# A change to a kernel

A Trainium2 kernel in raw Bass. Each change is traced through the code before it is run; then its result is given, and at the end why.

## The inputs

From the reference program:

~~~python
D_MODEL = 1024
BATCH = 1
SEQ = 1024
DEPTH = 1
CHUNK = 64
MIX_WIDTH = D_MODEL
POOL_WIDTH = MIX_WIDTH // 2
POOL_WINDOWS = (2, 4, 8, 16)
POOL_GROUPS = len(POOL_WINDOWS)
POOL_GROUP_DIM = POOL_WIDTH // POOL_GROUPS
HGRN_WIDTH = MIX_WIDTH - POOL_WIDTH
HGRN_EXPAND = 128
HGRN_HEADS = HGRN_WIDTH // HGRN_EXPAND
HGRN_DK = HGRN_EXPAND
HGRN_DV = HGRN_WIDTH // HGRN_HEADS
IN_COLS = POOL_WIDTH + 4 * HGRN_WIDTH
D_FF = 2816
CONV_WIDTH = 3
LN_EPS = 1e-5
RMS_EPS = 1e-6
ALPHA = (2.0 * DEPTH) ** 0.25
BETA = (8.0 * DEPTH) ** -0.25
_first_inputs = first_inputs
_narrow_inputs = first_inputs
MIX_WIDTH_2 = D_MODEL
ATTN_WIDTH = MIX_WIDTH_2 // 2
CONV_WIDTH_2 = MIX_WIDTH_2 - ATTN_WIDTH
HEAD_DIM = 64
N_ATTN_HEADS = ATTN_WIDTH // HEAD_DIM
N_CONV_GROUPS = CONV_WIDTH_2 // HEAD_DIM
CONV_KERNEL = 31
D_FF_2 = 4 * D_MODEL
Q_BLOCK = 128
EPS = 1e-6
IN_COLS_2 = 3 * ATTN_WIDTH + 2 * CONV_WIDTH_2 + N_ATTN_HEADS
_first_inputs_2 = second_inputs
CTX_LEN = 256
G_A = 4
def setup_inputs(seed=0):
    out = dict(first_inputs(seed))
    for name, value in second_inputs(seed + 1).items():
        if name != "x":
            out[name + "_2"] = value
    for name, value in third_inputs(seed + 2).items():
        if name != "x":
            out[name + "_3"] = value
    return out
def setup_inputs(seed=0):
    import zlib
    import numpy as np
    out = dict(_drawn_inputs(seed))
    spreads = {}
    factors = {}
    for name, (base, spread) in spreads.items():
        noise = np.random.default_rng([zlib.crc32(name.encode()), seed]).standard_normal(out[name].shape)
        drawn = base * np.exp(spread * noise) if base else spread * noise
        out[name] = __import__('jax').numpy.asarray(drawn.astype(out[name].dtype))
    for name, factor in factors.items():
        out[name] = (out[name] * factor).astype(out[name].dtype)
    return out
~~~

## The kernel

This version passes the check below. Parts that the changes do not touch are left out, as marked.

~~~python
from contextlib import ExitStack, contextmanager
import numpy as np
import concourse.bass as bass
from concourse import mybir
from concourse.alu_op_type import AluOpType as ALU
ACT = mybir.ActivationFunctionType
F32 = mybir.dt.float32
F32R = mybir.dt.float32r
AX_X = mybir.AxisListType.X
ds = bass.ds
P = 128
D = 1024
T = 1024
KT = D // P
HALF = 512
# ... lines 16 to 21 left out
CTX = 256
# ... lines 23 to 40 left out
class Core:
    def __init__(self, nc, ctx, inputs, out):
        self.nc, self.inp, self.out = nc, inputs, out
        def sb(name, shape, dt=F32):
            return ctx.enter_context(nc.sbuf_tensor(name, shape, dt))
# ... lines 46 to 49 left out
        self.X = over("residual", 0, [P, KT, T])
        self.H = over("gemm_input", 8, [P, KT, T])
        self.M = over("mixer", 16, [P, 20, T])
        self.T = over("scratch", 36, [P, 4, T])
        self.W = over("weight_slots", 40, [P, 4, SLAB])
        self.XR = over("residual_r", 0, [P, KT, T], F32R)
        self.HR = over("gemm_input_r", 8, [P, KT, T], F32R)
# ... lines 57 to 59 left out
        self.PW = over("pairs", 36, [P, 12, T])
        self.PWR = over("pairs_r", 36, [P, 12, T], F32R)
# ... lines 62 to 72 left out
        self.ones_d = sb("ones_d", [P, P])
# ... lines 74 to 80 left out
        self.gate_bias = sb("gate_bias", [P, 8])
        self.gate_tmp = sb("v_rstd", [P, 8])
        self.row_par = sb("row_params", [P, 4])
        self.logit_rows, self.max_in = self.rows[64:68, 0:T], self.rows[96:100, 0:T]
# ... lines 85 to 94 stand in the diff
        return self.par[:, at + j:at + j + n]
    def mask(self, level):
        return self.masks[:, level:level + 1, :].to_broadcast([P, NC_, P])
    @contextmanager
    def stage(self, *names):
        nc = self.nc
        self.stages += 1
        sems = [nc.alloc_semaphore(name=f"{n}_{self.stages}") for n in names]
# ... lines 103 to 120 left out
    def load_pair(self, sp, slot, dst, name, i):
        src = self.inp[name][i * P:(i + 1) * P, :].rearrange("p (a n) -> p a n", n=T)
        sp.dma_start(dst, src).then_inc(self.landed[slot], 16)
# ... lines 124 to 151 left out
def block1_mix(c, prefetch):
    M, H, PS, S = c.M, c.H, c.PS, c.small
    V = M[:, 16:20, :].rearrange("p a (b n) -> p (a b) n", n=HALF)
    halves = [slice(n * HALF, (n + 1) * HALF) for n in range(2)]
# ... lines 156 to 158 left out
    Wl, E = [c.T[:, 0, :], c.T[:, 1, :]], [c.T[:, 2, :], c.T[:, 3, :]]
# ... lines 160 to 187 left out
    before = {what: rounds[i - 2] if i >= 2 else None for i, what in enumerate(rounds)}
# ... lines 189 to 194 left out
    with c.stage("products", "drained", "hi_ready", "lo_ready", "w_hi", "w_lo", "pieces", "masks_set", "bounds", "exps", "chain",
# ... lines 196 to 243 left out
        def _(pe):
            def bank_free(what):
                if free_at[what]:
                    pe.wait_ge(drained, free_at[what])
            def unit(p, n, ks=range(KT), x_waits=False):
                if ks[0] == 0:
                    pe.wait_ge(w_lo, p + 1)
                    bank_free((p, n))
                for k in ks:
                    w = [c.WR[:, 2 * (p % 2) + x, k * P:(k + 1) * P] for x in range(2)]
                    out = PS[:, bank[p, n], :]
                    if x_waits:
                        pe.wait_ge(lo_ready, n * KT + k + 1)
                    pe.matmul(out, w[0], c.HR[:, k, halves[n]], start=k == 0, stop=False)
                    pe.matmul(out, w[0], c.XR[:, k, halves[n]], start=False, stop=False)
                    mm = pe.matmul(out, w[1], c.HR[:, k, halves[n]], start=False, stop=k == KT - 1)
                if ks[-1] == KT - 1:
                    mm.then_inc(products, 1)
# ... lines 262 to 284 left out
            def pair_free(what):
                prev = before[what]
# ... lines 287 to 377 left out
        def _(act):
            def drain(p, n, how):
                act.wait_ge(products, at[p, n])
                act.activation(target[p][:, halves[n]], PS[:, bank[p, n], :], how).then_inc(drained, 1)
# ... lines 382 to 385 left out
            def drain_pooled(count):
                for _ in range(count):
# ... lines 388 to 390 left out
                    act.activation(H[:, g, halves[n]], PS[:, bank[what], :], ACT.Identity,
                                   scale=c.vec("pool_scale", g)).then_inc(drained, 1)
# ... lines 393 to 512 left out
        def _(dve):
# ... lines 514 to 546 left out
            def sums(h):
                dve.wait_ge(logf, h + 1)
                dve.wait_ge(keys_ready, h + 1)
                dve.tensor_tensor_scan(bb(h), reset, lagged[h % 2], 0.0, ALU.mult, ALU.add).then_inc(summed, 1)
# ... lines 551 to 645 left out
            for h in range(4):
# ... lines 647 to 684 left out
                else:
                    dve.wait_ge(products, at[fill[-1]])
                    for g in range(3):
                        gate(g)
                if h == 3:
                    low_mix(range(0, 4))
                    dve.wait_ge(weight_hi, 1)
                    dve.tensor_tensor(c.PWR[:, 4, :], c.PW[:, 4, :], c.PWR[:, 5, :].bitcast(F32), ALU.subtract).then_inc(weight_lo, 1)
                    low_mix(range(4, 7))
                normalize(h)
            gate(3)
    for slot in range(2):
# ... lines 697 to 703 stand in the diff
        self.s = {name: s.get(name + f"_{n}") for name in NORM_SEMS}
# ... lines 705 to 711 stand in the diff
        self.acc0, self.mean0 = sum(4 if b.whole else 7 for b in of), len(of)
        self.split0 = 8 * sum(b.kind != "x" for b in before)
        self.half = slice(n * HALF, (n + 1) * HALF)
        self.acc = self.rstd = c.norm_half(n)
        mean, total = banks or (n, 2 + n)
        self.mean_bank, self.sum_bank = c.PS[:, mean, :], c.PS[:, total, :]
    def wait(self, eng, name, value):
        if name not in self.carried:
            eng.wait_ge(self.s[name], value)
    def x(self, k):
        return self.c.X[:, k, self.half]
    def work(self, k):
        return (self.c.X if self.kind in ("x", "both") else self.c.H)[:, k, self.half]
    def hi(self, k):
        return (self.c.XR if self.kind == "next" else self.c.MR)[:, k, self.half]
    def sq(self, k):
        if self.squares_in is not None:
            return self.squares_in[:, k // 2, (k % 2) * HALF:(k % 2 + 1) * HALF]
        return self.c.norm_half(2 + k)
# ... lines 731 to 737 stand in the diff
            dve.wait_ge(before.s["sums_done"], before.q + 1)
        dve.tensor_tensor(self.sq(2 * j), self.x(2 * j), self.x(2 * j + 1), ALU.add).then_inc(self.s["acc"], 1)
    def whole_mean(self, pe):
        for j in range(4):
            pe.wait_ge(self.s["acc"], self.acc0 + j + 1)
            mm = pe.matmul(self.mean_bank, self.c.ones_d[:, :], self.sq(2 * j), start=j == 0, stop=j == 3)
        mm.then_inc(self.s["mean_done"], 1)
    def sums(self, pe):
        for j in range(4):
            if j >= self.paired:
                pe.wait_ge(self.s["paired"], 4 * self.q + j + 1 - self.paired)
            mm = pe.matmul(self.sum_bank, self.c.ones_d[:, :], self.sq(2 * j), start=j == 0, stop=j == 3)
        mm.then_inc(self.s["sums_done"], 1)
    def add(self, eng, k, ready=None):
        if self.centred and k:
            if ready is not None:
                eng.wait_ge(*ready)
            if k >= 2:
                eng.wait_ge(self.s["acc"], self.acc0 + k - 1)
            eng.tensor_tensor(self.acc, self.x(0) if k == 1 else self.acc, self.x(k), ALU.add).then_inc(self.s["acc"], 1)
    def centre(self, dve, ks=range(KT)):
        if self.centred:
            if ks[0] == 0:
                self.wait(dve, "mean_done", self.mean0 + 1)
            for k in ks:
                dve.tensor_tensor(self.work(k), self.x(k), self.mean_bank, ALU.subtract).then_inc(self.s["centred"], 1)
    def pairs(self, eng, js=range(4)):
        for j in js:
            self.wait(eng, "squared", 8 * self.q + 2 * j + 2)
            eng.tensor_tensor(self.sq(2 * j), self.sq(2 * j), self.sq(2 * j + 1), ALU.add).then_inc(self.s["paired"], 1)
    def scale(self, dve, k):
        if k == 0:
            self.wait(dve, "rstd_ready", self.q + 1)
        if self.centred and not self.lean:
            dve.tensor_tensor(self.work(k), self.work(k), self.rstd, ALU.mult).then_inc(self.s["scaled"], 1)
        else:
            dve.scalar_tensor_tensor(out=self.work(k), in0=self.work(k) if self.centred else self.x(k), scalar=self.g(k),
                                     in1=self.rstd, op0=ALU.mult, op1=ALU.mult).then_inc(self.s["scaled"], 1)
    def low(self, dve, k):
        if self.centred and not self.lean:
            dve.wait_ge(self.s["applied"], self.applied0 + k + 1)
        else:
            dve.wait_ge(self.s["scaled"], 8 * self.q + k + 1)
        dve.wait_ge(self.s["hi_ready"], self.split0 + k + 1)
        if self.lean:
            dve.scalar_tensor_tensor(out=self.c.HR[:, k, self.half], in0=self.work(k), scalar=self.b(k),
                                     in1=self.hi(k).bitcast(F32), op0=ALU.add, op1=ALU.subtract).then_inc(self.s["lo_ready"], 1)
            return
        dve.tensor_tensor(self.c.HR[:, k, self.half], self.work(k), self.hi(k).bitcast(F32),
                          ALU.subtract).then_inc(self.s["lo_ready"], 1)
    def scale_low(self, dve, lag, between=None):
        for k in range(KT + lag):
            if k < KT:
                self.scale(dve, k)
# ... lines 792 to 795 left out
    def squares(self, act, ks=range(KT)):
        if self.prev is not None and ks[0] == 0:
            act.wait_ge(self.prev.s["sums_done"], self.prev.q + 1)
        for k in ks:
            if self.centred:
                act.wait_ge(self.s["centred"], self.full0 + k + 1)
# ... lines 802 to 807 stand in the diff
        act.activation(self.rstd, self.sum_bank, ACT.Ln, bias=self.eps).then_inc(self.s["logs"], 1)
        act.wait_ge(self.s["logs"], self.q + 1)
        act.activation(self.rstd, self.rstd, ACT.Exp, scale=-0.5).then_inc(self.s["rstd_ready"], 1)
    def apply(self, act, ks=range(KT)):
        for k in ks:
            hi = self.hi(k)
            if self.spilled is not None and k % 4 == 0:
                act.wait_ge(self.spilled[k // 4], 16)
            if self.centred or self.kind != "x":
                act.wait_ge(self.s["scaled"], 8 * self.q + k + 1)
            if not self.centred:
                if self.kind != "x":
                    act.activation(hi, self.work(k), ACT.Copy).then_inc(self.s["hi_ready"], 1)
                continue
            if self.lean:
                act.activation(hi, self.work(k), ACT.Identity, bias=self.b(k)).then_inc(self.s["hi_ready"], 1)
                continue
            if self.kind != "x":
                act.activation(hi, self.work(k), ACT.Identity, scale=self.g(k), bias=self.b(k)).then_inc(self.s["hi_ready"], 1)
                act.wait_ge(self.s["hi_ready"], self.split0 + k + 1)
            act.activation(self.work(k), self.work(k), ACT.Identity, scale=self.g(k),
                           bias=self.b(k)).then_inc(self.s["applied"], 1)
SIDE_SEMS = ("cond_ready", "ctx_in", "ctx_out", "ctx_mean", "ctx_centred", "ctx_sq", "ctx_sums", "ctx_log", "ctx_rstd",
             "ctx_scaled", "ada_a", "ada_b", "gemv", "summed", "ada_kept", "ada_step")
class ContextSide:
    FIRST, GROUPS, BOTH = 3, 12, 4
    def __init__(self, c):
        flat = lambda a: a.rearrange("p a b -> p (a b)")
        ctx = lambda a: flat(a).rearrange("p (k n) -> p k n", n=CTX)
        self.c = c
        self.x, self.sq = ctx(c.norm_tiles[0]), ctx(c.norm_tiles[1][:, 0:2, :])
        self.rstd = c.norm_tiles[1][:, 2, 0:CTX]
        self.part = [a.rearrange("p a (b n) -> p (a b) n", n=HALF) for a in (c.norm_tiles[0], c.norm_tiles[1][:, 0:2, :])]
        self.acc = [c.norm_tiles[1][:, 2, 0:HALF], c.norm_tiles[1][:, 2, HALF:]]
# ... lines 842 to 884 left out
NORM_SEMS = ("acc", "mean_done", "centred", "squared", "paired", "sums_done", "logs", "rstd_ready", "scaled", "hi_ready",
# ... lines 886 to 891 left out
def chain_stage(c, w_out, up, down, N, first, last, mix_scale=None, mix_gate=None, conv=False, bias=None, gate=None, alpha=None,
                x_affine=None, mix_src=None, prefetch=(), store=None, side=None, follow=None, lead=None):
    KD = 1 if conv else 2
    E = N - 1
    X, PS = c.X, c.PS
# ... lines 897 to 900 left out
    halves = [slice(n * HALF, (n + 1) * HALF) for n in range(2)]
    two = len(first) == 2
    mix_src = mix_src or (lambda k: c.H[:, k, :])
    units = [(0, 0), (1, 0), (0, 1), (1, 1)] + [(ch, n) for ch in range(2, E - 1) for n in range(2)]
# ... lines 905 to 907 left out
    half_at = counted(units)
    downs = [(ch, n) for ch in range(E - 1) for n in range(2)] + [(E, 0), (E, 1)]
    down_at = counted([(ch, n, m) for ch, n in downs for m in range(KT)])
# ... lines 911 to 940 left out
    unused = () if conv else ("tail_kept", "padded", "zeroed", "tap_done", "conv_done", "gelu_done", "prod_done")
    names = tuple(name for name in CHAIN_SEMS if name not in unused) + tuple(f"{name}_{n}" for name in NORM_SEMS for n in range(2))
    c.follow_at = seen[0]
    if side is not None:
        names += SIDE_SEMS
# ... lines 946 to 952 stand in the diff
            side.s = s
        if attention:
            lead.s = s
        (split_hi, split_ready, mix_hi, mix_lo, wo_done, wo_drained, x_scaled, up_done, up_drained, tail_kept, padded, zeroed,
         tap_done, conv_done, gelu_done, prod_done, hid_hi, hid_sq, hid_ready, down_done, down_drained) = [s.get(name) for name in CHAIN_SEMS]
        A, prev = [[], []], None
        for n in range(2):
            for spec in first:
                prev = HalfNorm(c, s, n, spec, A[n], prev, lambda k, n=n: (wo_drained, 8 * n + k + 1))
                A[n].append(prev)
        B, F = [], None
        for n in range(2):
            spread = dict(banks=(0, 0), squares_in=c.M[:, 12:16, :]) if follow is not None and n and not conv else {}
            prev = HalfNorm(c, s, n, last, A[n], prev, lambda k, n=n: (down_drained, down_at[E, n, k]), **spread)
            B.append(prev)
            if follow is not None and n == 0:
                F = HalfNorm(c, s, 0, follow, A[0] + [prev], prev,
                             lambda k, b=prev: (b.s["applied"], b.applied0 + k + 1))
        @block.sync
        def _(sp):
            def load_down(ch):
                if conv:
                    sp.dma_start(tiles_of("down", ch)[0], c.inp[down][ch * P:(ch + 1) * P, :]).then_inc(c.landed[2 + ch % 2], 16)
# ... lines 976 to 990 left out
            for ch in range(2, N):
# ... lines 992 to 996 left out
                if side is not None and ch == 4:
                    sp.wait_ge(s["ctx_scaled"], 1)
                    side.load(sp, 0, 0)
                    sp.dma_start(c.ctx_norm.rearrange("p (k n) -> p k n", n=CTX), side.sq).then_inc(s["ctx_out"], 16)
# ... lines 1001 to 1007 left out
                if conv:
                    sp.wait_ge(down_done, down_at[ch - 2, 1, 7])
                    load_down(ch)
                else:
# ... lines 1012 to 1014 left out
                    sp.wait_ge(down_done, down_at[ch - 2, 1, 7])
                    load_down(ch - 1)
            if side is not None:
                sp.wait_ge(up_done, up_at[E, 1, 1])
                sp.dma_start(c.PW[:, 8:10, :], c.ctx_norm.rearrange("p (a n) -> p a n", n=T)).then_inc(c.ctx_landed, 16)
                sp.wait_ge(c.ctx_landed, 16)
            if follow is not None and conv:
                sp.wait_ge(up_done, up_at[E - 1, 1, 1])
                c.load_pair(sp, 0, c.PW[:, 4:8:2, :], "w_in_2", 0)
                sp.wait_ge(up_done, up_at[E, 1, 1])
                c.load_pair(sp, 1, c.PW[:, 8:12:2, :], "w_in_2", 1)
                c.load_pair(sp, 2, c.M[:, 12:16:2, :], "w_in_2", 2)
# ... lines 1027 to 1034 stand in the diff
                sp.dma_start(c.spill[:, :, halves[0]], X[:, :, halves[0]]).then_inc(s["spilled"], 16)
                sp.wait_ge(s["spilled"], 16)
            if prefetch:
                sp.wait_ge(down_done, 8 * len(downs))
                prefetch_after(c, sp, None, 0, prefetch)
            if store is not None:
                for n in range(2):
                    for e in range(2):
                        sp.wait_ge(B[n].s["applied"], B[n].applied0 + 4 * e + 4)
                        sp.dma_start(c.out[:, 4 * e:4 * e + 4, halves[n]],
                                     X[:, 4 * e:4 * e + 4, halves[n]]).then_inc(store[2 * n + e], 16)
# ... lines 1046 to 1048 left out
        def _(pe):
            def mix_waits(n):
                return {k: (mix_lo, left_at[n, k]) for k in range(KT) if (n, k) in left_at}
            def unit(out, w_lo, w_hi, n, ready=None, middle=None):
                for k in range(KT):
                    if middle is not None and k == KT // 2:
                        middle(pe)
                    at = slice(k * P, (k + 1) * P)
                    if ready is not None and k in ready:
                        pe.wait_ge(*ready[k])
                    pe.matmul(out, w_hi[:, at], c.MR[:, k, halves[n]], start=k == 0, stop=False)
                    pe.matmul(out, w_hi[:, at], c.HR[:, k, halves[n]], start=False, stop=False)
                    mm = pe.matmul(out, w_lo[:, at], c.MR[:, k, halves[n]], start=False, stop=k == KT - 1)
                return mm
            def mix_unit(n, m, middle=None):
# ... lines 1064 to 1068 left out
                _, w_lo, w_hi = mix_tiles(m)
                unit(PS[:, 4 + idx % 4, :], w_lo, w_hi, n, mix_waits(n) if m == 0 else None, middle).then_inc(wo_done, 1)
            def up_unit(ch, n, m, middle=None):
# ... lines 1072 to 1078 left out
                _, w_lo, w_hi = tiles_of("up", ch)
                norm = A[n][-1]
                unit(PS[:, 2 * m + n, :], w_lo[:, m, :], w_hi[:, m, :], n,
                     {k: (norm.s["lo_ready"], norm.split0 + 1 + k) for k in range(KT)} if ch == 0 and m == 0 else None, middle).then_inc(up_done, 1)
            def down_half(ch, n, ms=range(KT)):
                pe.wait_ge(split_ready, split_at["down", ch])
                pe.wait_ge(hid_ready, hid_at[ch, n, KD - 1])
                _, w_lo, w_hi = tiles_of("down", ch)
# ... lines 1087 to 1098 left out
            def down_last(n, ms):
                for ch in (E - 1, E):
                    pe.wait_ge(split_ready, split_at["down", ch])
                    pe.wait_ge(hid_ready, hid_at[ch, n, KD - 1])
                    _, w_lo, w_hi = tiles_of("down", ch)
# ... lines 1104 to 1218 left out
        def _(act):
# ... lines 1220 to 1227 left out
            def round_slab(kind, ch):
                slot = ch % 2 if kind == "up" else down_slot[ch]
                act.wait_ge(c.landed[slot], landed_at[kind, ch])
                src, _, hi = tiles_of(kind, ch)
                act.activation(hi, src, ACT.Copy).then_inc(split_hi, 1)
# ... lines 1233 to 1262 left out
            def affine(n):
                norm = A[n][1]
                for k in range(KT):
                    act.wait_ge(norm.s["centred"], norm.full0 + k + 1)
                    act.activation(X[:, k, halves[n]], X[:, k, halves[n]], ACT.Identity, scale=x_affine[0],
                                   bias=x_affine[1](k)).then_inc(x_scaled, 1)
# ... lines 1269 to 1353 left out
            for ch in range(2, E - 1 if conv else E):
# ... lines 1355 to 1367 left out
                else:
# ... lines 1369 to 1378 left out
                    if side is not None and ch == 2:
                        act.preload_act_table_set("natural_log_exp_and_others")
                        act.wait_ge(s["ctx_centred"], 1)
                        act.activation(side.sq, side.x, ACT.Square).then_inc(s["ctx_sq"], 1)
                        act.wait_ge(s["ctx_sums"], 1)
                        act.activation(side.rstd, PS[:, 1, 0:CTX], ACT.Ln, bias=c.ln_eps[:, :]).then_inc(s["ctx_log"], 1)
                        act.wait_ge(s["ctx_log"], 1)
                        act.activation(side.rstd, side.rstd, ACT.Exp, scale=-0.5).then_inc(s["ctx_rstd"], 1)
                    if side is not None and side.group(ch) is not None:
                        side.keep(act, side.group(ch))
            if conv:
# ... lines 1390 to 1401 left out
                round_slab("down", E)
# ... lines 1403 to 1405 left out
                B[0].squares(act)
                gelu(E - 1, 1)
                round_hidden(E - 1, 1)
# ... lines 1409 to 1414 stand in the diff
                for k in range(KT):
                    B[0].apply(act, range(k, k + 1))
                    F.squares(act, range(k, k + 1))
                return
            round_slab("down", E - 1)
            evacuate(E, 0, 0)
            evacuate(E, 0, 1)
            round_slab("down", E)
            if follow is not None:
                B[0].squares(act)
# ... lines 1425 to 1428 left out
            if follow is not None:
# ... lines 1430 to 1432 left out
                B[1].squares(act, range(2, 7))
                F.root(act)
                B[1].squares(act, range(7, 8))
            else:
                for n in range(2):
                    B[n].squares(act)
                    B[n].root(act)
                    B[n].apply(act)
        if follow is not None and conv:
            @block.gpsimd
            def _(pool):
# ... lines 1444 to 1452 stand in the diff
                B[0].pairs(pool)
                for k in range(1, KT):
                    F.add(pool, k, (B[0].s["scaled"], 8 * B[0].q + 8))
                B[1].pairs(pool, range(0, 1))
                F.pairs(pool)
                B[1].pairs(pool, range(1, 3))
        @block.vector
        def _(dve):
            def split_mix_pair(m):
                dve.wait_ge(split_hi, split_at["mix", m])
                src, lo, hi = mix_tiles(m)
                dve.tensor_tensor(lo, src, hi.bitcast(F32), ALU.subtract).then_inc(split_ready, 1)
# ... lines 1465 to 1469 left out
            def split_slab(kind, ch):
                dve.wait_ge(split_hi, split_at[kind, ch])
                src, lo, hi = tiles_of(kind, ch)
                dve.tensor_tensor(lo, src, hi.bitcast(F32), ALU.subtract).then_inc(split_ready, 1)
# ... lines 1474 to 1510 left out
            def drain(ch, n, m, norm=None):
                x, ps = X[:, m, halves[n]], PS[:, 4 + m % 4, :]
                at = down_at[ch, n, m]
                dve.wait_ge(down_done, at)
                if ch >= 1:
                    dve.wait_ge(down_drained, down_at[ch - 1 if ch < E else E - 2, n, m])
                elif x_affine is not None:
                    dve.wait_ge(x_scaled, 8 * n + m + 1)
                if ch == 0 and alpha is not None:
                    dve.scalar_tensor_tensor(out=x, in0=x, scalar=alpha, in1=ps, op0=ALU.mult,
                                             op1=ALU.add).then_inc(down_drained, 1)
                elif gate is not None:
                    dve.scalar_tensor_tensor(out=x, in0=ps, scalar=gate(m), in1=x, op0=ALU.mult,
                                             op1=ALU.add).then_inc(down_drained, 1)
                else:
                    dve.tensor_tensor(x, x, ps, ALU.add).then_inc(down_drained, 1)
                if norm is not None and norm.centred and m:
                    dve.wait_ge(down_drained, at)
                    norm.add(dve, m)
            def drains(ch, n, ms=range(KT), norm=None):
                for m in ms:
                    drain(ch, n, m, norm)
# ... lines 1533 to 1721 left out
            b0, b1 = B
            if conv:
                conv_tile(E - 1, 0, 0)
                drains(E - 2, 0, range(0, 4))
# ... lines 1726 to 1728 left out
                drains(E - 2, 0, range(4, 8))
                low_hidden(E - 1, 0, 0)
                drains(E - 2, 1, range(0, 4))
                split_slab("down", E - 1)
                drains(E - 2, 1, range(4, 8))
# ... lines 1734 to 1739 left out
                drains(E, 0)
                b0.centre(dve)
                conv_tile(E - 1, 1, 1)
                product(E - 1, 1)
                low_hidden(E - 1, 1, 0)
                conv_tile(E, 1, 0)
# ... lines 1746 to 1757 stand in the diff
            split_slab("down", E)
            drains(E, 0, range(KT), b0)
            if follow is not None:
                low_hidden(E, 1, 0)
                for k in range(KT):
                    b0.scale(dve, k)
                low_hidden(E, 1, 1)
                for m in range(4):
                    drain(E, 1, m)
                    F.centre(dve, range(2 * m, 2 * m + 2))
                drains(E, 1, range(4, 5))
                c.follow_split(dve, s["slab_hi"], s["slab_lo"])
                drains(E, 1, range(5, 8))
# ... lines 1771 to 1775 left out
            drains(E, 1, range(0, 4), b1)
            for k in range(KT):
                b0.scale(dve, k)
            drains(E, 1, range(4, 8), b1)
# ... lines 1780 to 1784 left out
def block2_project(c, final, norm):
    M, H, PS, TAPS = c.M, c.H, c.PS, 31
# ... lines 1787 to 1791 left out
    halves = [slice(n * HALF, (n + 1) * HALF) for n in range(2)]
    units = [(i, m, n) for n in range(2) for i in range(3) for m in range(2)]
    units += [(i, m, n) for i in range(3, 9) for m in range(1 if i == GATE else 2) for n in range(2)]
    unit_at = counted(units)
    v_at = {(i, t): 34 + 8 * (i - 9) + t + 1 for i in (9, 10) for t in range(NC_)}
# ... lines 1797 to 1803 stand in the diff
                 "spilled_1", "set_up", "q_landed", "k_landed", "logits_landed", "operands", *names) as (
# ... lines 1805 to 1812 stand in the diff
            if i == 2:
                return M[:, 12:16:2, :], c.MR[:, 0:4:2, :], c.MR[:, 1:4:2, :]
            at, n = 4 + 4 * slot[i], 1 if i == GATE else 2
            return (c.PW[:, at:at + 2 * n:2, :], c.PWR[:, at:at + 2 * n:2, :], c.PWR[:, at + 1:at + 2 * n:2, :])
        @block.sync
        def _(sp):
            for e, done in enumerate((spilled_0, spilled_1)):
                sp.wait_ge(B1.s["applied"], 4 * e + 4)
                sp.dma_start(c.spill[:, 4 * e:4 * e + 4, halves[1]], c.X[:, 4 * e:4 * e + 4, halves[1]]).then_inc(done, 16)
            for i in range(3, SLABS):
                sp.wait_ge(products, last_of[i - 3 if i < 5 else i - 2])
                if i == GATE:
                    sp.dma_start(tiles(i)[0], c.inp["w_in_2"][i * P:(i + 1) * P, 0:T].unsqueeze(1)).then_inc(c.landed[slot[i]], 16)
                elif i < 9:
                    c.load_pair(sp, slot[i], tiles(i)[0], "w_in_2", i)
                else:
                    c.load_pair(sp, slot[i], tiles(i)[0], "w_v_2", i - 9)
# ... lines 1830 to 1835 left out
            for x, landed in enumerate((q_landed, k_landed)):
                sp.wait_ge(drained, unit_at[5 + 2 * x, 0, 1])
                for y in (0, 64):
                    sp.dma_start(M[y:y + 64, 4 + x, :], M[0:64, 8 + 4 * x, :]).then_inc(landed, 16)
# ... lines 1840 to 1846 stand in the diff
            def then(ins):
                nonlocal done
                done += 1
                ins.then_inc(set_up, 1)
                pool.wait_ge(set_up, done)
            pool.wait_ge(F1.s["sums_done"], 1)
            then(pool.memset(c.logit_rows, 1.0))
            then(pool.memset(c.max_in, 1.0))
            for e in range(2):
                then(pool.memset(c.values[e][:, :, 64 - 64 * e:128 - 64 * e], 1.0))
                own, other = slice(64 * e, 64 * e + 64), slice(64 - 64 * e, 128 - 64 * e)
# ... lines 1858 to 1862 left out
            then(pool.tensor_copy(c.PWR[64:68, 2, :], c.max_in))
# ... lines 1864 to 1866 left out
            then(pool.tensor_copy(c.PWR[64:68, 3, :], c.logit_rows))
            pool.wait_ge(q_landed, 32)
            pool.tensor_copy(c.PWR[0:64, 2, :], M[0:64, 4, :]).then_inc(operands, 1)
        @block.tensor
        def _(pe):
# ... lines 1872 to 1878 stand in the diff
                bank_free(at)
# ... lines 1880 to 1903 stand in the diff
                _, w_lo, w_hi = tiles(i)
                for t in range(NC_):
                    at = v_at[i, t]
                    bank_free(at)
                    out, ts = PS[:, (at - 1) % 8, 0:256], slice(t * P, (t + 1) * P)
                    for k in range(KT):
                        a, ks = k // 4, slice(k % 4 * 256, (k % 4 + 1) * 256)
                        pe.matmul(out, c.XR[:, k, ts], w_hi[:, a, ks], start=k == 0, stop=False)
                        pe.matmul(out, c.XR[:, k, ts], w_lo[:, a, ks], start=False, stop=False)
                        mm = pe.matmul(out, c.HR[:, k, ts], w_hi[:, a, ks], start=False, stop=k == KT - 1)
                    mm.then_inc(products, 1)
        @block.scalar
        def _(act):
            def round_slab(i):
                act.wait_ge(c.landed[slot[i]], base[slot[i]] + 16 * in_slot[i])
                src, _, hi = tiles(i)
                act.activation(hi, src, ACT.Copy).then_inc(split_hi, 1)
            def evacuate(i, m, n, out, func=ACT.Copy):
                at = unit_at[i, m, n]
                act.wait_ge(products, at)
                act.activation(out, PS[:, (at - 1) % 8, :], func).then_inc(drained, 1)
            def gate_pair(i, m, n):
                if m == 0:
# ... lines 1927 to 1942 stand in the diff
                gate_pair(*u)
            round_slab(3)
            for u in units[8:12]:
                gate_pair(*u)
            evacuate(3, 0, 0, M[:, 3, halves[0]])
            round_slab(4)
# ... lines 1949 to 1951 left out
            for n in range(2):
                at = unit_at[GATE, 0, n]
                act.wait_ge(products, at)
                act.activation(z[:, halves[n]], PS[0:8, (at - 1) % 8, :], ACT.Identity,
                               bias=c.row_par[0:8, 0:1]).then_inc(drained, 1)
                if n == 0:
                    round_slab(GATE + 1)
            act.wait_ge(drained, unit_at[GATE, 0, 1])
            act.activation(l, z, ACT.Abs).then_inc(row_step, 1)
            act.wait_ge(row_step, 1)
            act.activation(l, l, ACT.Exp, scale=-1.0).then_inc(row_step, 1)
            act.wait_ge(row_step, 2)
            act.activation(l, l, ACT.Ln, bias=1.0).then_inc(row_step, 1)
            for i in range(5, 9):
                for m in range(2):
                    for n in range(2):
                        evacuate(i, m, n, M[:, 8 + 2 * (i - 5) + m, halves[n]])
                        if m == 0 and n == 0:
                            round_slab(i + 1)
            for i in (9, 10):
                for t in range(NC_):
                    at = v_at[i, t]
                    act.wait_ge(products, at)
                    act.activation(V[:, t, (i - 9) * 256:(i - 8) * 256], PS[:, (at - 1) % 8, 0:256], ACT.Copy).then_inc(drained, 1)
                    if i == 9 and t == 2:
                        round_slab(10)
# ... lines 1978 to 1984 stand in the diff
                dve.wait_ge(drained, unit_at[k, 1, 1])
                if k:
                    dve.wait_ge(taps, k * TAPS)
# ... lines 1988 to 1996 left out
                        dve.wait_ge(taps, k * TAPS + j)
                        dve.scalar_tensor_tensor(out=out, in0=U[:, j:j + T], scalar=w, in1=out, op0=ALU.mult,
                                                 op1=ALU.add).then_inc(taps, 1)
# ... lines 2000 to 2009 stand in the diff
            F1.scale_low(dve, 2)
            gated(0)
            conv(0, 0, 8)
# ... lines 2013 to 2045 left out
def block2_mix(c, prefetch):
    M, H, PS, S = c.M, c.H, c.PS, c.small
    halves = [slice(n * HALF, (n + 1) * HALF) for n in range(2)]
# ... lines 2049 to 2058 left out
    sq = [[half_tile(c.PW[:, 11, :], n) for n in range(2)], [half_tile(spare[:, 2, :], 1)] * 2]
# ... lines 2060 to 2113 left out
    with c.stage("ones_set", "raw_landed_0", "raw_landed_1", "logits_landed", "from_act", "from_dve",
# ... lines 2115 to 2402 left out
        def _(act):
# ... lines 2404 to 2414 left out
            def maxima(h, g):
# ... lines 2416 to 2419 left out
                act.activation(max_rows[u % 2][:, 0, :], rows_bank(("turn", h, g))[0:4, 0:P], ACT.Copy,
                               scale=-1.0).then_inc(max_hi, 1)
# ... lines 2422 to 2444 left out
            def bias(i):
# ... lines 2446 to 2466 left out
            def gate(k):
                act.wait_ge(ln_scaled, 4 + k + 1)
                act.activation(M[:, k, :], M[:, k, :], ACT.Silu, scale=c.vec("conv_ln_g_2", k),
                               bias=c.vec("conv_ln_b_2", k)).then_inc(gated, 1)
# ... lines 2471 to 2637 left out
        self.sq = [c.PW[:, 11, self.half], c.norm_tiles[1][:, 2, self.half]]
# ... lines 2639 to 2651 left out
        act.activation(self.rstd, self.rstd, ACT.Exp, scale=-0.5).then_inc(self.s["tail_act"], 1)
# ... lines 2653 to 2671 left out
def block3_mixer(c, prefetch, final, norm):
    M, H, PS, S, rows = c.M, c.H, c.PS, c.small, c.rows
    base = list(c.loads)
    halves = [slice(n * HALF, (n + 1) * HALF) for n in range(2)]
# ... lines 2676 to 2711 left out
    gain, bias = c.T[:, 3, 0:HALF], c.T[:, 3, HALF:]
# ... lines 2713 to 2724 left out
    def tiles(name):
        if name in ("q", "vals0", "v0"):
            return M[:, 0:4:2, :], c.hidR[:, 0:4:2, :], c.hidR[:, 1:4:2, :]
        if name == "o0":
            return c.norm_tiles[0][:, 0:1, :], c.o_slotR[:, 0:1, :], c.o_slotR[:, 1:2, :]
        if name == "o1":
            return M[:, 2:3, :], c.hidR[:, 2:3, :], c.hidR[:, 3:4, :]
        at, n = {"gate": (10, 1), "o2": (4, 1), "o3": (6, 1), "u1": (8, 2)}.get(name, (4, 2))
        return c.PW[:, at:at + 2 * n:2, :], c.PWR[:, at:at + 2 * n:2, :], c.PWR[:, at + 1:at + 2 * n:2, :]
# ... lines 2734 to 2743 left out
    units = [("gate", 0, 0)] + [(w, m, 0) for w in "qk" for m in range(2)]
# ... lines 2745 to 2759 left out
    with c.stage(*norm_names, "spilled", "sel_landed", "rows_out", "gb_landed_0", "gb_landed_1", "wq_landed_0", "wq_landed_1", "tables_landed",
# ... lines 2761 to 2773 left out
        ns, spilled = dict(zip(norm_names, sems)), sems[len(norm_names)]
        B1 = HalfNorm(c, {f"{name}_1": ns.get(f"{name}_final") for name in NORM_SEMS}, 1, final, [], None, None, banks=(0, 0),
                      squares_in=M[:, 12:16, :], carried=("squared",), paired=3)
        F0 = HalfNorm(c, ns, 0, norm, [], None, None, carried=("rstd_ready",))
        F1 = HalfNorm(c, ns, 1, norm, [], None, None, banks=(4, 6), spilled=(spilled, spilled))
# ... lines 2779 to 2873 left out
        def _(pe):
            def bank_free(u):
                if freed_by[u]:
                    pe.wait_ge(drained, freed_by[u])
            def lo_ready(w):
# ... lines 2879 to 2882 left out
            def unit(w, m, n, ready=None):
                u = (w, m, n)
                lo_ready(w)
                bank_free(u)
                out = PS[:, bank_of[u], :]
                _, lo, hi = tiles(w)
                for k in range(KT):
                    ks = slice(k * P, (k + 1) * P)
                    if ready is not None:
                        pe.wait_ge(ready, k + 1)
                    pe.matmul(out, hi[:, m, ks], c.XR[:, k, halves[n]], start=k == 0, stop=False)
                    pe.matmul(out, hi[:, m, ks], c.HR[:, k, halves[n]], start=False, stop=False)
                    mm = pe.matmul(out, lo[:, m, ks], c.XR[:, k, halves[n]], start=False, stop=k == KT - 1)
                mm.then_inc(products, 1)
# ... lines 2897 to 3093 left out
        def _(act):
            def round_slab(w):
                slot, n = in_slot[w]
                act.wait_ge(c.landed[slot], base[slot] + 16 * n)
                src, _, hi = tiles(w)
                act.activation(hi, src, ACT.Copy).then_inc(split_hi, 1)
# ... lines 3100 to 3120 left out
            def gates(n):
                act.wait_ge(products, done_at["gate", 0, n])
                act.activation(rows[:, halves[n]], PS[:, bank_of["gate", 0, n], :], ACT.Identity,
                               bias=c.row_par[:, 1:2]).then_inc(drained, 1)
# ... lines 3125 to 3132 left out
            for k in range(KT):
                scale, shift = [c.ada[:, 2 * (i + k) + 1:2 * (i + k) + 2] for i in (8, 0)]
# ... lines 3135 to 3147 left out
            act.activation(rows[:, T:TT], PS[:, bank_of["gate_ctx", 0], 0:CTX], ACT.Identity,
                           bias=c.row_par[:, 1:2]).then_inc(drained, 1)
# ... lines 3150 to 3463 left out
def build(nc, inputs, out, blocks=(1, 2, 3), upto=99):
    with ExitStack() as ctx:
        c = Core(nc, ctx, inputs, out)
        c.rms_eps = ctx.enter_context(nc.sbuf_tensor("rms_eps", [P, 1], F32))
        c.ln_eps = ctx.enter_context(nc.sbuf_tensor("ln_eps", [P, 1], F32))
# ... lines 3469 to 3484 left out
        X, H, XR, HR = [tile_of(b) for b in (c.X, c.H, c.XR, c.HR)]
        g = lambda name: lambda k: c.vec(name, k)
        ones_d, ln_eps, rms_eps = c.ones_d[:, :], c.ln_eps[:, :], c.rms_eps[:, :]
# ... lines 3488 to 3595 left out
~~~

## The check

Each version is built for the chip and then run in the instruction-level simulator with its race detector on. The run must end, and the outputs must be finite and agree with the reference within bounds. A version can fail by a data race, a semaphore race, a deadlock, NaN or inf, wrong values, a read of memory that it has not written, or a refusal by the build. The simulator fills memory that was never written with NaN and refuses most reads of bytes that still belong to an earlier tile.

## Change 1, to the kernel above

~~~diff
--- before.py
+++ after.py
@@ -85,10 +85,12 @@
         self.values = [self.norm_tiles[1][:, e, :].rearrange("p (t n) -> p t n", n=P) for e in range(2)]
         self.mean_of = [self.masks[:, 4 + e, :] for e in range(2)]
         self.upper = self.small[:, 40:41]
+        self.rest_of_sum = self.M[:, 9, HALF:T]
         self.ones_h = sb("ones_half", [P, P])
         self.PS = ctx.enter_context(nc.psum_tensor("psum", [P, 8, 512], F32))
         self.landed = [ctx.enter_context(nc.semaphore(f"slab_landed_{i}")) for i in range(4)]
         self.loads = [0] * 4
+        self.first_spilled = [ctx.enter_context(nc.semaphore(f"first_spilled_{i}")) for i in range(2)]
         self.retired, self.stages = [], 0
     def vec(self, name, j=0, n=1):
         at = param_columns()[0][name][0]
@@ -697,7 +699,7 @@
         c.loads[slot] += 80
 class HalfNorm:
     def __init__(self, c, s, n, spec, before, prev, x_ready, banks=None, squares_in=None, carried=(), paired=0,
-                 spilled=None):
+                 spilled=None, rest=None):
         self.c, self.n, self.prev, self.x_ready = c, n, prev, x_ready
         self.kind, self.centred = spec["kind"], spec.get("centre", True)
         self.g, self.b, self.eps = spec["g"], spec.get("b"), spec["eps"]
@@ -705,7 +707,7 @@
         self.carried, self.spilled, self.squares_in = carried, spilled, squares_in
         self.whole = bool(before) and before[-1].kind == "x" and spec["kind"] == "split"
         self.q = len(before)
-        self.paired = paired
+        self.paired, self.rest = paired, rest
         self.lean = self.centred and self.kind in ("split", "next")
         of = [b for b in before if b.centred]
         self.full0, self.applied0 = 8 * len(of), 8 * sum(not b.lean for b in of)
@@ -731,7 +733,10 @@
     def mean(self, pe):
         if self.centred:
             self.wait(pe, "acc", self.acc0 + 7)
-            pe.matmul(self.mean_bank, self.c.ones_d[:, :], self.acc, start=True, stop=True).then_inc(self.s["mean_done"], 1)
+            mm = pe.matmul(self.mean_bank, self.c.ones_d[:, :], self.acc, start=True, stop=self.rest is None)
+            if self.rest is not None:
+                mm = pe.matmul(self.mean_bank, self.c.ones_d[:, :], self.rest, start=False, stop=True)
+            mm.then_inc(self.s["mean_done"], 1)
     def add_pair(self, dve, j, before):
         dve.wait_ge(before.s["applied"], before.applied0 + 2 * j + 2)
         if j == 0:
@@ -802,6 +807,11 @@
             else:
                 act.wait_ge(*self.x_ready(k))
             act.activation(self.sq(k), self.work(k) if self.centred else self.x(k), ACT.Square).then_inc(self.s["squared"], 1)
+    def squares_of(self, act, norm):
+        act.wait_ge(self.prev.s["sums_done"], self.prev.q + 1)
+        for k in range(KT):
+            act.wait_ge(norm.s["scaled"], 8 * norm.q + k + 1)
+            act.activation(self.sq(k), norm.work(k), ACT.Square, scale=norm.g(k), bias=norm.b(k)).then_inc(self.s["squared"], 1)
     def root(self, act):
         act.preload_act_table_set("natural_log_exp_and_others")
         self.wait(act, "sums_done", self.q + 1)
@@ -946,7 +956,7 @@
     if attention:
         names += TAIL_SEMS
     if follow is not None:
-        names += ("spilled",) if conv else ("spilled", "slab_hi", "slab_lo")
+        names += ("slab_hi", "rest") if conv else ("spilled", "slab_hi", "slab_lo")
     with c.stage(*names) as (block, *sems):
         s = dict(zip(names, sems))
         if side is not None:
@@ -1027,8 +1037,7 @@
                 for e in range(2):
                     sp.wait_ge(B[0].s["applied"], B[0].applied0 + 4 * e + 4)
                     sp.dma_start(c.spill[:, 4 * e:4 * e + 4, halves[0]],
-                                 X[:, 4 * e:4 * e + 4, halves[0]]).then_inc(s["spilled"], 16)
-                sp.wait_ge(s["spilled"], 32)
+                                 X[:, 4 * e:4 * e + 4, halves[0]]).then_inc(c.first_spilled[e], 16)
             elif follow is not None:
                 c.follow_slabs(sp)
                 sp.wait_ge(B[0].s["scaled"], 8 * B[0].q + 8)
@@ -1409,6 +1418,8 @@
                 pad_half(E)
                 evacuate(E, 1, 0)
                 evacuate(E, 1, 1)
+                act.wait_ge(c.landed[0], c.follow_at + 16)
+                act.activation(c.PWR[:, 5:8:2, :], c.PW[:, 4:8:2, :], ACT.Copy).then_inc(s["slab_hi"], 1)
                 gelu(E, 1)
                 round_hidden(E, 1)
                 B[0].root(act)
@@ -1444,9 +1455,9 @@
                 for k in range(1, KT):
                     B[0].add(pool, k, (down_drained, down_at[E, 0, k]))
                 B[0].pairs(pool)
-                for k in range(1, KT):
+                for k in range(1, 5):
                     B[1].add(pool, k, (down_drained, down_at[E, 1, k]))
-                F.pairs(pool, range(0, 3))
+                F.pairs(pool, range(0, 2))
         if follow is not None and not conv:
             @block.gpsimd
             def _(pool):
@@ -1746,12 +1757,22 @@
                 conv_tile(E, 1, 1)
                 product(E, 1)
                 low_hidden(E, 1, 0)
-                for k in range(0, 4):
+                drains(E, 1, range(0, 2))
+                b0.scale(dve, 0)
+                drain(E, 1, 2)
+                b0.scale(dve, 1)
+                drain(E, 1, 3)
+                for k in range(2, 8):
                     b0.scale(dve, k)
-                for m in range(4):
-                    drain(E, 1, m)
-                    b0.scale(dve, 4 + m)
-                drains(E, 1, range(4, 8))
+                drains(E, 1, range(4, 7))
+                dve.wait_ge(prod_done, half_at[E, 1])
+                dve.wait_ge(down_drained, down_at[E, 1, 6])
+                dve.tensor_tensor(c.rest_of_sum, X[:, 5, halves[1]], X[:, 6, halves[1]], ALU.add).then_inc(s["rest"], 1)
+                drain(E, 1, 7)
+                dve.wait_ge(down_drained, down_at[E, 1, 7])
+                dve.wait_ge(s["rest"], 1)
+                dve.tensor_tensor(c.rest_of_sum, c.rest_of_sum, X[:, 7, halves[1]], ALU.add).then_inc(s["rest"], 1)
+                F.pairs(dve, range(2, 4))
                 return
             low_hidden(E, 0, 0)
             low_hidden(E, 0, 1)
@@ -1797,7 +1818,7 @@
     last_of = [unit_at[i, 0 if i == GATE else 1, 1] for i in range(9)] + [v_at[9, 7], v_at[10, 7]]
     slot = [0, 1, 2] + [(i + 1) % 2 for i in range(3, SLABS)]
     in_slot = [slot[:i + 1].count(slot[i]) for i in range(SLABS)]
-    names = ["paired_0", "sums_done_0", "logs_0", "rstd_ready_0", "scaled_0", "hi_ready_0", "lo_ready_0"]
+    names = ["sums_done_0", "logs_0", "rstd_ready_0", "scaled_0", "hi_ready_0", "lo_ready_0"]
     names += ["mean_done_1", "centred_1", "squared_1", "paired_1", "sums_done_1", "logs_1", "rstd_ready_1", "scaled_1", "applied_1"]
     names += [f"next_{n}" for n in ("squared", "paired", "sums_done", "logs", "rstd_ready", "scaled", "hi_ready", "lo_ready")]
     with c.stage("products", "drained", "split_hi", "split_ready", "u_ready", "taps", "row_step", "padded", "spilled_0",
@@ -1805,8 +1826,8 @@
             block, products, drained, split_hi, split_ready, u_ready, taps, row_step, padded, spilled_0, spilled_1, set_up, q_landed,
             k_landed, logits_landed, operands, *sems):
         ns = dict(zip(names, sems))
-        F0 = HalfNorm(c, ns, 0, norm, [], None, None, banks=(6, 7), carried=("squared",), paired=3)
-        B1 = HalfNorm(c, ns, 1, final, [], F0, None, banks=(6, 7), carried=("acc",))
+        F0 = HalfNorm(c, ns, 0, norm, [], None, None, banks=(6, 7), carried=("squared",), paired=4, spilled=c.first_spilled)
+        B1 = HalfNorm(c, ns, 1, final, [], F0, None, banks=(6, 7), carried=("acc",), rest=c.rest_of_sum)
         F1 = HalfNorm(c, {f"{name}_1": ns.get(f"next_{name}") for name in NORM_SEMS}, 1, norm, [], B1,
                       lambda k: (B1.s["applied"], k + 1), banks=(6, 6), spilled=(spilled_0, spilled_1))
         def tiles(i):
@@ -1840,7 +1861,6 @@
                 sp.wait_ge(landed, 32)
         @block.gpsimd
         def _(pool):
-            F0.pairs(pool, range(3, 4))
             B1.pairs(pool)
             F1.pairs(pool)
             done = 0
@@ -1872,7 +1892,22 @@
             def bank_free(at):
                 if at > 8:
                     pe.wait_ge(drained, at - 8)
-            def unit(i, m, n, ready=None):
+            def first_units(n, ready):
+                pe.wait_ge(split_ready, 1)
+                _, w_lo, w_hi = tiles(0)
+                for m in range(2):
+                    bank_free(unit_at[0, m, n])
+                for k in range(KT):
+                    ks = slice(k * P, (k + 1) * P)
+                    pe.wait_ge(ready, k + 1)
+                    for m in range(2):
+                        out = PS[:, (unit_at[0, m, n] - 1) % 8, :]
+                        pe.matmul(out, w_hi[:, m, ks], c.XR[:, k, halves[n]], start=k == 0, stop=False)
+                        pe.matmul(out, w_hi[:, m, ks], c.HR[:, k, halves[n]], start=False, stop=False)
+                        mm = pe.matmul(out, w_lo[:, m, ks], c.XR[:, k, halves[n]], start=False, stop=k == KT - 1)
+                        if k == KT - 1:
+                            mm.then_inc(products, 1)
+            def unit(i, m, n, middle=None):
                 pe.wait_ge(split_ready, i + 1)
                 _, w_lo, w_hi = tiles(i)
                 at = unit_at[i, m, n]
@@ -1880,24 +1915,21 @@
                 out = PS[:, (at - 1) % 8, :]
                 for k in range(KT):
                     ks = slice(k * P, (k + 1) * P)
-                    if ready is not None:
-                        pe.wait_ge(ready, k + 1)
+                    if middle is not None and k == KT // 2:
+                        middle(pe)
                     pe.matmul(out, w_hi[:, m, ks], c.XR[:, k, halves[n]], start=k == 0, stop=False)
                     pe.matmul(out, w_hi[:, m, ks], c.HR[:, k, halves[n]], start=False, stop=False)
                     mm = pe.matmul(out, w_lo[:, m, ks], c.XR[:, k, halves[n]], start=False, stop=k == KT - 1)
                 mm.then_inc(products, 1)
             B1.mean(pe)
             F0.sums(pe)
-            unit(0, 0, 0, F0.s["lo_ready"])
-            unit(0, 1, 0)
-            unit(1, 0, 0)
-            B1.sums(pe)
+            first_units(0, F0.s["lo_ready"])
+            unit(1, 0, 0, B1.sums)
             unit(1, 1, 0)
-            unit(2, 0, 0)
+            unit(2, 0, 0, F1.sums)
             unit(2, 1, 0)
-            F1.sums(pe)
-            unit(0, 0, 1, F1.s["lo_ready"])
-            for u in units[7:]:
+            first_units(1, F1.s["lo_ready"])
+            for u in units[8:]:
                 unit(*u)
             for i in (9, 10):
                 pe.wait_ge(split_ready, i + 1)
@@ -1927,16 +1959,15 @@
                     evacuate(i, 0, n, M[:, i, halves[n]])
                 else:
                     evacuate(i, 1, n, M[:, 4 + i, halves[n]], ACT.Sigmoid)
-            round_slab(0)
+            round_slab(1)
             F0.root(act)
-            F0.apply(act)
-            round_slab(1)
-            B1.squares(act)
+            for k in range(KT):
+                F0.apply(act, range(k, k + 1))
+                B1.squares(act, range(k, k + 1))
             round_slab(2)
             B1.root(act)
-            for k in range(KT):
-                B1.apply(act, range(k, k + 1))
-                F1.squares(act, range(k, k + 1))
+            F1.squares_of(act, B1)
+            B1.apply(act)
             F1.root(act)
             F1.apply(act)
             for u in units[:8]:
@@ -1978,7 +2009,8 @@
         @block.vector
         def _(dve):
             def split_slab(i):
-                dve.wait_ge(split_hi, i + 1)
+                if i:
+                    dve.wait_ge(split_hi, i)
                 src, lo, hi = tiles(i)
                 dve.tensor_tensor(lo, src, hi.bitcast(F32), ALU.subtract).then_inc(split_ready, 1)
             def gated(k):
@@ -2000,10 +2032,9 @@
             dve.memset(U[:, 0:TAPS - 1], 0.0).then_inc(padded, 1)
             dve.wait_ge(padded, 1)
             split_slab(0)
-            B1.centre(dve, range(0, 4))
+            B1.centre(dve)
             F0.scale_low(dve, 2)
             split_slab(1)
-            B1.centre(dve, range(4, 8))
             split_slab(2)
             for k in range(KT):
                 B1.scale(dve, k)
~~~

### Trace

1. Hunks in order.
   - Core: adds `rest_of_sum = self.M[:, 9, HALF:T]` and two lasting semaphores `first_spilled`.
   - HalfNorm: adds `rest`, a second matmul in `mean`, and `squares_of`.
   - chain_stage names: conv swaps `"spilled"` for `"slab_hi", "rest"`.
   - SP: the half-0 spill signals `first_spilled[e]`, and the wait for 32 is gone.
   - ACT: rounds w_in_2 slab 0 into `PWR[:, 5:8:2]`.
   - Pool: B[1].add covers k=1..4, F.pairs covers 0..1.
   - DVE: drains and scales are reordered, the rest is summed, F.pairs covers 2..3.
   - block2_project: `paired_0` and a pool pair are dropped, F0 and B1 get new arguments, PE gets `first_units` and `middle`, ACT and DVE are reordered, and split_hi counts shift by one.

2. Mean. Pool adds x0..x4 into norm_half(1). DVE forms X5+X6, then adds X7. The first DVE add waits `down_drained, down_at[E, 1, 6]`, which covers drains 5 and 6. The second waits for drain 7 and `rest` ≥ 1. Then `start=True, stop=False` followed by `start=False, stop=True` accumulates both in bank 6. Each channel appears once. Both operands are fp32 [128, 512] in SBUF. "acc" is carried, so no wait for 7 survives against four increments; the end of the stage orders the sums before PE reads them.

3. Is M[:, 9, HALF:T] free when written? The definition of the conv buffers is left out. What is printed: `tiles(2)` pairs M[:, 12:16:2] with MR[:, 0:4:2], so the norm's rounded operand starts at M12. Block 3 pairs M[:, 0:4:2] with `hidR[:, 0:4:2]`, so the first hidden operands start at M0. M9 lies between, which suits an evacuation or product tile. The DVE waits `prod_done, half_at[E, 1]` first. It has also passed `b0.scale(dve, 0)`, which waits for rstd_ready from B[0].root, issued on ACT after `round_hidden(E, 1)`. Nothing printed contradicts it. In block 2 the printed writer of M9 is `evacuate(i, m, n, M[:, 8 + 2 * (i - 5) + m, ...])` at i=5, far behind the mean. U's location is left out.

4. Does the new DVE order in the chain deadlock? Drains (E,1,0..3) now precede scales 2..7. They need down_done, which needs hidden tiles produced before by `low_hidden(E, 1, 0)`. B[0]'s root needs pool pairs and PE sums, neither waiting on scales in the printed lines. ACT's apply k waits for scaled, and F.squares follows apply. `F.pairs(dve, range(2, 4))` comes last and waits for squares whose scales are already issued. PE's exact order is left out, but no cycle appears.

5. `paired_0` now gets increments from pool and DVE for F. B[0].sums waits on the same semaphore. F's squares follow B[0].apply, hence B[0]'s sums, so these increments cannot meet that wait. F0 has paired=4, so `if j >= self.paired` never reads the missing semaphore, and all four pairs were finished in the chain.

6. Slab 0. SP loads PW 4 and 6 after up_done of E-1. ACT waits `c.landed[0], c.follow_at + 16` and writes PWR 5 and 7. `follow_at = seen[0]`; how seen is counted is left out, though it is the count of slot 0's loads by name. The preceding up slab's reads are ordered through SP's wait. ACT had already executed `round_slab("down", E)`, so SP had issued that load and can go on. In block 2, tiles(0) gives at=4, src 4/6, hi 5/7: the same bytes. split_slab(0) needs no wait across the stage.

7. split_hi: rounds are slabs 1, 2, 3, ..., giving 1, 2, 3. `split_slab(i)` waits i. The counts agree.

8. Spill. F0.apply writes XR over X half 0. It waits `self.spilled[k // 4]` ≥ 16 at k=0 and k=4, even when called with single k. Each semaphore has one DMA, and 16 is its full completion, which the Trainium skill's DMA page makes the point at which everything has landed. The overwrite is ordered after the read.

9. PE order in block 2. first_units(0) writes banks 0 and 1, products 1 and 2. The two groups interleave, but in separate banks, so by the Trainium skill's PSUM page neither start clears the other. unit(1,0,0) is in bank 2 while B1.sums writes bank 7; unit(2,0,0) is in bank 4 while F1.sums writes bank 6. Bank 7's earlier reader, F0's Ln, precedes B1.squares on ACT, and B1.sums waits for the pairs of those squares. Bank 6's reader B1.centre precedes scaled, then squares_of. first_units(1) writes banks 6 and 7 after F1's lo_ready, behind both Ln reads. units[8:] starts at product 9. Correct.

10. Deadlock in block 2? DVE: centre 0..7 after mean, then F0.scale_low. ACT: apply k, squares k, with centred already reached. Then round_slab(2) precedes B1.root, and DVE split_slab(2) precedes B1.scale. PE reaches B1.sums after split_ready 2, F1.sums after split_ready 3. Each wait has an earlier producer.

11. squares_of computes Square(g·work+b), the same affine as `apply` for kind "x". It waits for B1's sums_done before reusing sq, and for scaled k+1 before reading work. B1.apply then overwrites X in place on ACT. Could it overtake the squares' reads? The queue is strict FIFO by the Trainium skill's PSUM page, and eight instructions separate each pair, but ACT neither waits for the squares nor drains between them, so some doubt stays.

12. Does F1.scale on DVE read X after B1.apply? Its wait is rstd_ready, whose Exp stands behind all eight applies on ACT; the old explicit x_ready link through `applied` is gone. The order rests on ACT finishing a strict FIFO in order, with Ln and its completion wait `act.wait_ge(self.s["logs"], ...)` between the last apply and Exp. The Trainium skill states FIFO, not completion order in so many words, so some doubt stays. F1.apply's overwrite waits for the spill, which waits for applied, and for scaled.

13. F1.root writes norm_half(1), shared with B1's rstd. F1's sums need squares behind all eight B1 scales, so its readers are done.

14. Weighing: no certain fault was found. The riskiest access is F1.scale's read of X, held by the ACT order behind rstd_ready; next is M9, held by `prod_done` with its layout unseen. A data race at either is the main alternative. A pass is the likelier result.

Verdict before the run: it passes the check (chance of passing: 73 in 100).

### Result

The version passed the check. It also gave the right result on a Trainium2 chip.

## Why change 1 passed

A near version read memory that it had not written, or went out of bounds:

~~~text
RuntimeError: Attempt to read data for sbuf tensor pairs_59 (id: 17) accessed memory that's potentially conflicting with
  - pairs_r_60 (line 49, 
~~~

From that version to this one:

~~~diff
--- before.py
+++ after.py
@@ -1420,5 +1420,5 @@
                 evacuate(E, 1, 1)
                 act.wait_ge(c.landed[0], c.follow_at + 16)
-                act.activation(c.PWR[:, 4:8:2, :], c.PW[:, 4:8:2, :], ACT.Copy).then_inc(s["slab_hi"], 1)
+                act.activation(c.PWR[:, 5:8:2, :], c.PW[:, 4:8:2, :], ACT.Copy).then_inc(s["slab_hi"], 1)
                 gelu(E, 1)
                 round_hidden(E, 1)
~~~

The riskiest spot is slab 0's rounding, moved from block 2's `round_slab(0)` into the chain stage. Block 2 no longer rounds that slab, so the chain must leave exactly what `split_slab(0)` expects.

With `slot[0]` = 0, `at` is 4, and `tiles(0)` returns source `PW[:, 4:8:2]`, low part `PWR[:, 4:8:2]` and high part `PWR[:, 5:8:2]`. The low part lies on the source's bytes and may replace them only after the source has been read. Writing `c.PWR[:, 5:8:2, :]` keeps the raw slab in pairs 4 and 6 and puts the rounded copy in 5 and 7.

The near version wrote `c.PWR[:, 4:8:2, :]`, so pairs 4 and 6 last belonged to `pairs_r`. The refused read of `pairs_59` against `pairs_r_60` is likely `split_slab(0)` reading `src`; the message does not name the instruction. Pairs 5 and 7 would also hold no rounded slab 0. Its effect on a chip is not run.

The rule, that most reads of bytes since written through another tensor are refused, comes from the check and the message; the layout comes from the code. `act.wait_ge(c.landed[0], c.follow_at + 16)` orders the load first, and the stage end, whose code is left out, has to order the rounding before the split, since `split_slab(0)` waits for nothing.

The trace in hindsight. The forecast was right. Step 6 decided it: "the same bytes" matches the rounding's target to `tiles(0)`, though the last step ranked other accesses as riskier. One count is false. Step 11 says "eight instructions separate each pair"; the remaining 7-k squares and the first k applies make seven between a square and its apply.

Step 3 rested on the left-out layout of M, and step 6 on the left-out count behind `follow_at`. Step 4 rested on PE's left-out order. The simulator's pass settles steps 3 and 12 for the checker; the chip run gave right values there, without proving every ordering.

To carry over. When a rounding is moved ahead into an earlier stage, check that it writes the exact tile the later split reads as its high part, and leaves the raw source intact where the low part shares the source's bytes.
